# A change to a kernel

A Trainium2 kernel in Tile. Each change is traced through the code before it is run; then its result is given, and at the end why.

## The inputs

From the reference program:

~~~python
D_MODEL = 1024
BATCH = 1
SEQ = 1024
DEPTH = 2
DEC_BATCH = 1
DEC_SEQ = 32
PAST_LEN = 256
CHUNK = 64
N_A_LAYERS = DEPTH // 2
N_B_LAYERS = DEPTH - N_A_LAYERS
A_EXPAND = 128
A_HEADS = D_MODEL // A_EXPAND
A_DK = A_EXPAND
A_DV = D_MODEL // A_HEADS
B_HEAD_DIM = 64
B_Q_HEADS = D_MODEL // B_HEAD_DIM
B_KV_HEADS = 4
B_GROUP = B_Q_HEADS // B_KV_HEADS
WINDOW = 128
WIN_CHUNKS = WINDOW // CHUNK
D_FF = -(-8 * D_MODEL // (3 * 256)) * 256
ROPE_THETA = 10000.0
NORM_EPS = 1e-6
kernel_name = "hgrn2_yoco_swa_sink_stream_step"
F32 = jnp.float32
_drawn_inputs = setup_inputs
def setup_inputs(seed: int = 0) -> dict:
    key = jax.random.key(seed)
    ks = jax.random.split(key, 24)
    nrm = jax.random.normal
    D = D_MODEL
    QW = B_Q_HEADS * B_HEAD_DIM
    KVW = B_KV_HEADS * B_HEAD_DIM
    return {
        "x_prompt": nrm(ks[0], (BATCH, SEQ, D), F32),
        "x_sample": nrm(ks[1], (DEC_BATCH, DEC_SEQ, D), F32),
        "state_hgrn": 0.5 * nrm(ks[2], (N_A_LAYERS, DEC_BATCH, A_HEADS, A_DK, A_DV), F32),
        "cache_k": nrm(ks[3], (DEC_BATCH, WINDOW, B_KV_HEADS, B_HEAD_DIM), F32),
        "cache_v": nrm(ks[4], (DEC_BATCH, WINDOW, B_KV_HEADS, B_HEAD_DIM), F32),
        "norm_mix_pre": 1.0 + 0.05 * nrm(ks[5], (DEPTH, D), F32),
        "norm_mix_post": 1.0 + 0.05 * nrm(ks[6], (DEPTH, D), F32),
        "norm_ffn_pre": 1.0 + 0.05 * nrm(ks[7], (DEPTH, D), F32),
        "norm_ffn_post": 1.0 + 0.05 * nrm(ks[8], (DEPTH, D), F32),
        "w_ffn_in": nrm(ks[9], (DEPTH, D, 2 * D_FF), F32) * D ** -0.5,
        "w_ffn_out": nrm(ks[10], (DEPTH, D_FF, D), F32) * D_FF ** -0.5,
        "w_a_in": nrm(ks[11], (N_A_LAYERS, D, 4 * D), F32) * D ** -0.5,
        "a_lower_bound": 0.1 * nrm(ks[12], (DEPTH, D), F32),
        "a_out_norm": 1.0 + 0.05 * nrm(ks[13], (N_A_LAYERS, A_HEADS, A_DV), F32),
        "w_a_out": nrm(ks[14], (N_A_LAYERS, D, D), F32) * D ** -0.5,
        "kv_norm": 1.0 + 0.05 * nrm(ks[15], (D,), F32),
        "w_kv": nrm(ks[16], (D, 2 * KVW), F32) * D ** -0.5,
        "w_b_q": nrm(ks[17], (N_B_LAYERS, D, QW), F32) * D ** -0.5,
        "b_sinks": 0.5 * nrm(ks[18], (N_B_LAYERS, B_Q_HEADS), F32),
        "w_b_out": nrm(ks[19], (N_B_LAYERS, QW, D), F32) * QW ** -0.5,
    }
def setup_inputs(seed=0):
    import zlib
    import numpy as np
    out = dict(_drawn_inputs(seed))
    spreads = {}
    factors = {'b_sinks': 8.0}
    for name, (base, spread) in spreads.items():
        noise = np.random.default_rng([zlib.crc32(name.encode()), seed]).standard_normal(out[name].shape)
        drawn = base * np.exp(spread * noise) if base else spread * noise
        out[name] = __import__('jax').numpy.asarray(drawn.astype(out[name].dtype))
    for name, factor in factors.items():
        out[name] = (out[name] * factor).astype(out[name].dtype)
    return out
~~~

## The kernel

This version passes the check below. Parts that the changes do not touch are left out, as marked.

~~~python
import numpy as np
from contextlib import ExitStack, nullcontext
import concourse.bass as bass
import concourse.bacc as bacc
import concourse.tile as tile
from concourse import bass_utils, mybir
F32 = mybir.dt.float32
F32R = mybir.dt.float32r
BF16 = mybir.dt.bfloat16
I32 = mybir.dt.int32
U8 = mybir.dt.uint8
AF = mybir.ActivationFunctionType
ALU = mybir.AluOpType
AX = mybir.AxisListType
PSUM = bass.MemoryType.PSUM
D = 1024
KT = 8
NP = 1024
NS = 32
NT = NP + NS
BL = [(0, 384), (384, 384), (768, 288)]
NB = 3
EPS = 1e-6
NF = 22
FBLK = [2, 4, 4, 4, 4, 4]
NEG = -1.0e38
PV = {n: 8 * i for i, n in enumerate(
    ["mix_pre0", "mix_post0", "ffn_pre0", "ffn_post0", "mix_pre1", "mix_post1", "ffn_pre1", "ffn_post1",
     "kv", "a_out", "lb0", "lb1"])}
def _masks():
    s = np.arange(128)[:, None]
    m = np.zeros((128, 704), np.float32)
    def level(group, unit, off, cols):
        w = 0
        for G in range(128 // group):
            for (b, delta) in cols:
                for i in range(unit):
                    t = G * group + b * unit + i
                    ok = (s // group == G) & ((s % group) // unit == b - delta)
                    m[:, off + w] = ok[:, 0]
                    w += 1
        return off + w
    o = level(4, 1, 0, [(0, 0), (1, 0), (2, 0), (3, 0), (1, 1), (2, 1), (3, 1), (2, 2), (3, 2), (3, 3)])
    rest = [(1, 1), (2, 1), (3, 1), (2, 2), (3, 2), (3, 3)]
    o = level(16, 4, o, rest)
    o = level(64, 16, o, rest)
    assert o == 704
    return m
def build(nc, tc, I, O, dbg=None):
    ctx = ExitStack()
    dbg = dbg or {}
    mult, add, sub, mn = ALU.mult, ALU.add, ALU.subtract, ALU.min
    cp = ctx.enter_context(tc.tile_pool(name="cp", bufs=1))
    xp = ctx.enter_context(tc.tile_pool(name="xp", bufs=1))
    tp = ctx.enter_context(tc.tile_pool(name="tp", bufs=1))
    pm = ctx.enter_context(tc.tile_pool(name="pm", bufs=4, space=PSUM))
    wp = ctx.enter_context(tc.tile_pool(name="wp", bufs=1))
    def pool(name, side="left"):
        p = tc.tile_pool(name=name, bufs=1, reuse_waits="tile", side=side)
        return p, p.__enter__()
    def close(p):
        p.__exit__(None, None, None)
    def tt(tag, bufs):
        return tp.tile([128, 384], F32, tag=tag, name=tag, bufs=bufs)
    def mmps():
        return pm.tile([128, 512], F32, tag="mm", name="mm")
    def tmp(bufs=4):
        return tp.tile([128, 384], F32, tag="tmp", name="tmp", bufs=bufs)
    ident = cp.tile([128, 128], F32, name="ident")
    nc.sync.dma_start(ident, I["ident"])
    pv = cp.tile([128, 96], F32, name="pv")
    nc.sync.dma_start(pv, I["pv"])
    ones = cp.tile([128, 128], F32, name="ones")
    nc.vector.memset(ones, 1.0)
    def pcol(name, k):
        c = PV[name] + k
        return pv[:, c:c + 1]
    def wunit(src, scale=None, lo=None):
        st = wp.tile([128, 1024], F32, tag="wst", name="wst", bufs=2)
        nc.sync.dma_start(st, src)
        wh = wp.tile([128, 1024], F32R, tag="wh", name="wh", bufs=4)
        wl = wp.tile([128, 1024], F32R, tag="wl", name="wl", bufs=4)
        if scale is not None:
            name, k0 = scale
            for k in range(4):
                s = slice(k * 256, k * 256 + 256)
                nc.scalar.activation(st[:, s], st[:, s], AF.Copy, scale=pcol(name, k0 + k))
        nc.scalar.copy(wh, st)
        (lo or nc.vector).tensor_tensor(wl, st, wh.bitcast(F32), sub)
        return wh, wl
    def wpair(arr, i, scale=None, lo=None):
        return [wunit(arr[2 * i + k], None if scale is None else (scale, 4 * k), lo) for k in range(2)]
    last_mm = [None]
    def mm_fm(ps, W, units, col, ah, al, nk=4, width=256, k_off=0):
        n = len(units) * nk * 3
        i = 0
        for u, (wh, wl) in enumerate(units):
            for k in range(nk):
                c = k * width + col
                h, l = wh[:, c:c + 128], wl[:, c:c + 128]
                a, b = ah(k_off + u * nk + k), al(k_off + u * nk + k)
                for (w, x) in ((h, a), (h, b), (l, a)):
                    last_mm[0] = nc.tensor.matmul(ps[:, :W], w, x, start=i == 0, stop=i == n - 1)
                    i += 1
    def mm_tm(ps, rows, units, xh, xl, t0):
        n = 24
        i = 0
        for u, (wh, wl) in enumerate(units):
            for k in range(4):
                h, l = wh[:, k * 256:k * 256 + 256], wl[:, k * 256:k * 256 + 256]
                kt = u * 4 + k
                a, b = xh[:, kt, t0:t0 + rows], xl[:, kt, t0:t0 + rows]
                for (x, w) in ((a, h), (b, h), (a, l)):
                    last_mm[0] = nc.tensor.matmul(ps[:rows, :256], x, w, start=i == 0, stop=i == n - 1)
                    i += 1
    def after_dense():
        return nullcontext() if last_mm[0] is None else tc.issue_after(last_mm[0].ins)
    def newton(dst, ss, n, cnt, wtag):
        v = tp.tile([128, n], F32, tag=wtag + "v", name="nv", bufs=2)
        t = tp.tile([128, n], F32, tag=wtag + "t", name="nt", bufs=2)
        nc.vector.tensor_scalar(v, ss, 1.0 / cnt, EPS, mult, add)
        nc.vector.tensor_scalar(dst.bitcast(I32), v.bitcast(I32), -0.5, float(0x5f3759df), mult, add)
        nc.vector.tensor_scalar(v, v, -0.5, None, mult)
        for _ in range(3):
            nc.vector.tensor_tensor(t, dst, dst, mult)
            nc.vector.tensor_tensor(t, t, v, mult)
            nc.vector.scalar_tensor_tensor(dst, t, 1.5, dst, add, mult)
    def newacc(b):
        acc = tt("acc", 3)
        if BL[b][1] < 384:
            nc.gpsimd.memset(acc[:, BL[b][1]:], 1.0)
        return acc
    def sq_acc(acc, W, src, first):
        if first:
            nc.scalar.activation(acc[:, :W], src, AF.Square)
        else:
            q = tmp()
            nc.scalar.activation(q[:, :W], src, AF.Square)
            nc.gpsimd.tensor_tensor(acc[:, :W], acc[:, :W], q[:, :W], add)
    def rstd(acc, r):
        ps = mmps()
        with after_dense():
            for j in range(3):
                nc.tensor.matmul(ps[:, j:j + 1], acc[:, j * 128:(j + 1) * 128], ones[:, 0:1], start=True, stop=True)
        newton(r, ps[:, 0:3], 3, D, "n3")
    def rbcast(dst, r, W):
        dm = tt("dm", 1).rearrange("p (a b) -> p a b", a=3)
        nc.vector.tensor_tensor(dm, ident.unsqueeze(1).broadcast_to([128, 3, 128]),
                                r.unsqueeze(2).broadcast_to([128, 3, 128]), mult)
        ps = mmps()
        with after_dense():
            nc.tensor.matmul(ps[:, :W], ones, dm.rearrange("p a b -> p (a b)")[:, :W], start=True, stop=True)
        nc.scalar.copy(dst[:, :W], ps[:, :W])
    def newx(b):
        W = BL[b][1]
        xh = xp.tile([128, KT, W], F32R, tag=f"xh{b}", name=f"xh{b}")
        xl = xp.tile([128, KT, W], F32R, tag=f"xl{b}", name=f"xl{b}")
        return xh, xl
    def put_x(b, k, src, xs, wname):
        W = BL[b][1]
        xh, xl = xs
        if wname is None:
            nc.scalar.copy(xh[:, k, :], src)
            nc.vector.tensor_tensor(xl[:, k, :], src, xh[:, k, :].bitcast(F32), sub)
        else:
            nc.scalar.activation(xh[:, k, :], src, AF.Copy, scale=pcol(wname, k))
            nc.vector.scalar_tensor_tensor(xl[:, k, :], src, pcol(wname, k), xh[:, k, :].bitcast(F32), mult, sub)
    def prenorm(b, acc):
        W = BL[b][1]
        r = cp.tile([128, 3], F32, tag=f"rt{b}", name=f"rt{b}")
        rstd(acc, r)
        rb = cp.tile([128, W], F32, tag=f"rb{b}", name=f"rb{b}")
        rbcast(rb, r, W)
        return r, rb
    def postnorm(b, mix, acc, w2, xold, wnext, spill, yout, done):
        W = BL[b][1]
        r2 = tp.tile([128, 3], F32, tag="r2", name="r2", bufs=2)
        rstd(acc, r2)
        yield
        rb2 = tt("rb2", 1)
        rbcast(rb2, r2, W)
        yield
        if yout is None:
            xs = newx(b)
            nacc = newacc(b)
        dst = spill if yout is None else yout
        for k in range(KT):
            xo = tt("xo", 2)
            nc.sync.dma_start(xo[:, :W], xold[:, k, :])
            t = tmp()
            nc.vector.scalar_tensor_tensor(t[:, :W], mix(k), pcol(w2, k), rb2[:, :W], mult, mult)
            nc.vector.tensor_tensor(xo[:, :W], t[:, :W], xo[:, :W], add)
            if yout is None:
                put_x(b, k, xo[:, :W], xs, wnext)
                sq_acc(nacc, W, xo[:, :W], k == 0)
            nc.sync.dma_start(dst[:, k, :], xo[:, :W])
        if yout is None:
            done(xs, None, None)
            yield
            r = cp.tile([128, 3], F32, tag=f"rt{b}", name=f"rt{b}")
            rstd(nacc, r)
            yield
            rb = cp.tile([128, W], F32, tag=f"rb{b}", name=f"rb{b}")
            rbcast(rb, r, W)
            done(xs, r, rb)
    def ffn(L, nx, post, wmix, w2, xold, wnext, spill, yout, res):
        gpc, gp = pool(f"fg{L}")
        gs = {}
        wu = {}
        def fin_mm(j, b):
            if j not in wu:
                wu[j] = wpair(I[f"wfi{L}"], j)
                gs[j] = (gp.tile([128, NT], F32R, tag="gh", name="gh", bufs=5),
                         gp.tile([128, NT], F32R, tag="gl", name="gl", bufs=5))
            W = BL[b][1]
            xh, xl = nx[b][0]
            pa, pb = mmps(), mmps()
            mm_fm(pa, W, wu[j], 0, lambda k: xh[:, k, :], lambda k: xl[:, k, :])
            mm_fm(pb, W, wu[j], 128, lambda k: xh[:, k, :], lambda k: xl[:, k, :])
            return pa, pb
        def fin_ev(j, b, pa, pb):
            c0, W = BL[b]
            rb = nx[b][2]
            gh, gl = gs[j]
            ta, tb = tmp(), tmp()
            nc.vector.tensor_tensor(ta[:, :W], pa[:, :W], rb[:, :W], mult)
            nc.scalar.activation(ta[:, :W], ta[:, :W], AF.Silu)
            nc.vector.tensor_tensor(tb[:, :W], pb[:, :W], rb[:, :W], mult)
            nc.vector.tensor_tensor(tb[:, :W], tb[:, :W], ta[:, :W], mult)
            nc.scalar.copy(gh[:, c0:c0 + W], tb[:, :W])
            nc.vector.tensor_tensor(gl[:, c0:c0 + W], tb[:, :W], gh[:, c0:c0 + W].bitcast(F32), sub)
        def fin(j, b):
            fin_ev(j, b, *fin_mm(j, b))
        fin(0, 0)
        fin(0, 1)
        next(post)
        fin(1, 0)
        next(post)
        next(post)
        fin(1, 1)
        ps = fin_mm(0, 2)
        for _ in post:
            pass
        fin_ev(0, 2, *ps)
        fin(1, 2)
        close(wmix)
        mpc, mp = pool(f"fm{L}", "right")
        mix = mp.tile([128, KT, NT], F32, tag="mix", name="mix")
        lu = {}
        def fout(fi, blocks, accs=None, units=None):
            f = FBLK[fi]
            w = 1024 // f
            base = sum(FBLK[:fi])
            for u in units or range(f):
                if accs is None or u not in lu:
                    lu[u] = wunit(I[f"wfo{L}"][base + u])
                unit = lu[u]
                for m in range(w // 128):
                    k = u * (w // 128) + m
                    for b in blocks:
                        c0, W = BL[b]
                        ps = mmps()
                        mm_fm(ps, W, [unit], m * 128, lambda q: gs[base + q][0][:, c0:c0 + W],
                              lambda q: gs[base + q][1][:, c0:c0 + W], nk=f, width=w)
                        dst = mix[:, k, c0:c0 + W]
                        if fi == 0:
                            nc.scalar.copy(dst, ps[:, :W])
                        else:
                            nc.vector.tensor_tensor(dst, dst, ps[:, :W], add)
                        if accs is not None:
                            if k == 0:
                                accs[b] = newacc(b)
                            sq_acc(accs[b], W, dst, k == 0)
        j = 2
        for fi in range(1, len(FBLK)):
            lu.clear()
            for q in range(FBLK[fi]):
                for b in range(NB):
                    fin(j, b)
                if q == 0:
                    fout(fi - 1, range(NB))
                j += 1
        accs = {}
        lu.clear()
        last = len(FBLK) - 1
        def tail(b):
            c0, W = BL[b]
            def done(*r):
                res[b] = r
            return postnorm(b, lambda k: mix[:, k, c0:c0 + W], accs[b], w2, xold[b], wnext,
                            None if spill is None else spill[b], None if yout is None else yout[b], done)
        fout(last, [0], accs)
        ts = {}
        def step(b):
            if b not in ts:
                ts[b] = tail(b)
            next(ts[b], None)
        for b in (1, 2):
            fout(last, [b], accs, [0])
            step(b - 1)
            fout(last, [b], accs, [1, 2])
            step(b - 1)
            step(b - 1)
            fout(last, [b], accs, [3])
        close(gpc)
        if yout is None:
            yield
        step(2)
        yield
        step(2)
        step(2)
        close(mpc)
        for b in (0, 1, 2):
            yield
            step(b)
            yield
            step(b)
    xs0d = [tc.dram_tile([128, KT, W], F32, name=f"xsa{b}") for b, (_, W) in enumerate(BL)]
    xs1d = [tc.dram_tile([128, KT, W], F32, name=f"xsb{b}") for b, (_, W) in enumerate(BL)]
    xs2d = [tc.dram_tile([128, KT, W], F32, name=f"xsc{b}") for b, (_, W) in enumerate(BL)]
    xin = [I[f"x{b}"] for b in range(NB)]
    V, KE = nc.vector, nc.gpsimd
    xs, rts, rbs = [None] * NB, [None] * NB, [None] * NB
    lb = cp.tile([128, 8], F32, name="lb")
    oml = cp.tile([128, 8], F32, name="oml")
    l0, l1 = pv[:, PV["lb0"]:PV["lb0"] + 8], pv[:, PV["lb1"]:PV["lb1"] + 8]
    mx = cp.tile([128, 8], F32, name="mx")
    e0 = cp.tile([128, 8], F32, name="e0")
    e1 = cp.tile([128, 8], F32, name="e1")
    V.tensor_tensor(mx, l0, l1, ALU.max)
    V.tensor_tensor(e0, l0, mx, sub)
    V.tensor_tensor(e1, l1, mx, sub)
    nc.scalar.activation(e0, e0, AF.Exp)
    nc.scalar.activation(e1, e1, AF.Exp)
    V.tensor_tensor(e1, e0, e1, add)
    V.reciprocal(e1, e1)
    V.tensor_tensor(lb, e0, e1, mult)
    V.tensor_scalar(oml, lb, -1.0, 1.0, mult, add)
    mbc, mb = pool("mb0", "right")
    omix, os = {}, [None] * NB
    nx = [None] * NB
    def outproj(b, arr, pre, w2, xold, wnext, spill):
        W = BL[b][1]
        oh, ol = os[b]
        mix = mb.tile([128, KT, 384], F32, tag="mixb", name="mixb", bufs=1)
        acc = newacc(b)
        for k in range(KT):
            if k % 2 == 0:
                units = wpair(arr, k // 2, scale=pre)
            ps = mmps()
            mm_fm(ps, W, units, (k % 2) * 128, lambda q: oh[:, q, :], lambda q: ol[:, q, :])
            nc.scalar.copy(mix[:, k, :W], ps[:, :W])
            sq_acc(acc, W, mix[:, k, :W], k == 0)
            yield
        def done(*r):
            nx[b] = r
        yield from postnorm(b, lambda k: mix[:, k, :W], acc, w2, xold[b], wnext, spill[b], None, done)
    def go(g, n=1):
        for _ in range(n):
            next(g, None)
    with tc.tile_pool(name="hp", bufs=1) as hp, \
            tc.tile_pool(name="hps", bufs=1, space=PSUM) as hps:
        def ht(tag, bufs=2):
            return hp.tile([128, 384], F32, tag=tag, name=tag, bufs=bufs)
        def xload(b, mid=None):
            W = BL[b][1]
            xs[b] = newx(b)
            acc = newacc(b)
            for k in range(KT):
                if k == 4 and mid is not None:
                    mid()
                xo = tt("xo", 2)
                nc.sync.dma_start(xo[:, :W], xin[b][:, k, :])
                put_x(b, k, xo[:, :W], xs[b], "mix_pre0")
                sq_acc(acc, W, xo[:, :W], k == 0)
            yield
            r = rts[b] = cp.tile([128, 3], F32, tag=f"rt{b}", name=f"rt{b}")
            rstd(acc, r)
            yield
            rb = rbs[b] = cp.tile([128, W], F32, tag=f"rb{b}", name=f"rb{b}")
            rbcast(rb, r, W)
        first_units = [wunit(I["wfq"][0])]
        xl0 = xload(0, lambda: first_units.append(wunit(I["wfq"][1])))
        next(xl0)
        msk = hp.tile([128, 704], U8, name="msk")
        for c in (0, 352):
# ... lines 387 to 389 left out
        NAT = 6
        atp = [hp.tile([128, 128], F32, name=f"atp{i}") for i in range(NAT)]
        ats = hp.tile([32, 32], F32, name="ats")
# ... lines 393 to 396 left out
        state = [hp.tile([128, 128], F32, name=f"state{h}") for h in range(8)]
        def vproj(p, b):
            units = wpair(I["wi"], p, lo=None)
            W = BL[b][1]
            vt = vts[p, b] = hp.tile([128, 3, 256], F32, tag="vt", name="vt", bufs=2)
            for jl in range(3):
                rows = min(128, W - jl * 128)
                ps = mmps()
                mm_tm(ps, rows, units, xs[b][0], xs[b][1], jl * 128)
                nc.scalar.activation(vt[:rows, jl, :], ps[:rows, :256], AF.Copy, scale=rts[b][:rows, jl:jl + 1])
        def gproj(p, b):
            units = wpair(I["wg"], p, lo=None)
            W = BL[b][1]
            ro = hp.tile([128, 6], F32, tag="ro", name="ro", bufs=2)
            newton(ro, ssq[p, b], 6, 128, "n6")
            for jl in range(3):
                rows = min(128, W - jl * 128)
                ps = mmps()
                mm_tm(ps, rows, units, xs[b][0], xs[b][1], jl * 128)
                sg = hp.tile([128, 256], F32, tag="sg", name="sg", bufs=2)
                rc = rts[b][:rows, jl:jl + 1]
# ... lines 418 to 423 left out
        def stage_a(h, b):
            W = BL[b][1]
            Wp = 384 if W == 384 else 320
            units = first_units if h == b == 0 else wpair(I["wfq"], h, lo=None)
            xh, xl = xs[b]
            c = dict(h=h, b=b, W=W, Wp=Wp)
            c["F"] = Ft = ht("F", 1)
            c["K"] = Kt = ht("K")
            c["XX"] = XX = hp.tile([128, 96, 10], F32, tag="XX", name="XX", bufs=2)
# ... lines 433 to 435 left out
            pf = mmps()
            mm_fm(pf, W, units, 0, lambda k: xh[:, k, :], lambda k: xl[:, k, :])
            pq_ = mmps()
            mm_fm(pq_, W, units, 128, lambda k: xh[:, k, :], lambda k: xl[:, k, :])
            if h == b == 0:
                for _ in xl0:
# ... lines 442 to 452 left out
            V.tensor_tensor(XX[:, :W // 4, 0:4], t[:, :W].rearrange("p (g i) -> p g i", i=4),
                            t2[:, :W].rearrange("p (g i) -> p g i", i=4), mult)
            return c
        def stage_b(c):
            Wp = c["Wp"]
            Ft, Kt, XX = c["F"], c["K"], c["XX"]
            W4, W16, G = Wp // 4, Wp // 16, Wp // 64
            c["YY"] = YY = hp.tile([128, 24, 28], F32, tag="YY", name="YY", bufs=1)
            c["ZZ"] = ZZ = hp.tile([128, 6, 112], F32, tag="ZZ", name="ZZ", bufs=1)
            c["K4"], c["K16"], c["K64"], c["Q64"] = K4, K16, K64, Q64 = ht("K4"), ht("K16", 1), ht("K64"), ht("Q64")
            SF = hp.tile([128, 96, 2], F32, tag="SF", name="SF", bufs=1)
            D4 = hp.tile([128, 96], F32, tag="D4", name="D4", bufs=1)
            D16 = hp.tile([128, 24], F32, tag="D16", name="D16", bufs=1)
            c["D64"] = D64 = hp.tile([128, 6], F32, tag="D64", name="D64", bufs=2)
            def suffix(Dv, n):
                KE.tensor_tensor(SF[:, :n, 1], Dv[:, :, 2], Dv[:, :, 3], mult)
                KE.tensor_tensor(SF[:, :n, 0], Dv[:, :, 1], SF[:, :n, 1], mult)
            Fv = Ft[:, :Wp].rearrange("p (g i) -> p g i", i=4)
            X = XX[:, :W4]
# ... lines 472 to 474 left out
            Y = YY[:, :W16]
# ... lines 476 to 509 left out
            Z = ZZ[:, :G]
            Zq = Z[:, :, 0:64].rearrange("p g (c b i) -> p g c b i", c=4, b=4)
            level(W16, 4, D4[:, :W4], Y,
                  lambda bb, s: (Zq[:, :, :, bb, :], s.rearrange("p (g c) i -> p g c i", c=4)),
                  K4[:, :Wp], K16[:, :Wp], D16[:, :W16])
            Qv = Q64[:, :Wp].rearrange("p (g c i) -> p g c i", c=4, i=16)
            level(G, 16, D16[:, :W16], Z, lambda bb, s: (Qv[:, :, bb, :], s),
                  K16[:, :Wp], K64[:, :Wp], D64[:, :G])
        def masked(at, rows, n4, n16, n64, p1, p2, p3):
# ... lines 519 to 528 left out
            if n64 == 0:
                V.copy_predicated(at[:, 16:32], msk[:rows, 512:528], p3)
                return
            a = at.rearrange("p (g i) -> p g i", i=64)
            m = msk[:rows, 512:512 + n64 * 96].rearrange("p (g x) -> p g x", x=96)
# ... lines 534 to 536 left out
        def stage_c(c):
            b = c["b"]
            Kt, XX, YY, ZZ, K4, K16, K64, Q64 = (c[n] for n in ("K", "XX", "YY", "ZZ", "K4", "K16", "K64", "Q64"))
            c["n"] = n = 3 if b < 2 else 2
            c["AT"] = []
            for q in range(n):
                pa = hps.tile([128, 512], F32, tag="hsc", name="psA", bufs=2)
                pb = hps.tile([128, 512], F32, tag="hsc", name="psB", bufs=2)
# ... lines 545 to 556 left out
            if b == 2:
                pa = hps.tile([128, 512], F32, tag="hsc", name="psA", bufs=2)
# ... lines 559 to 563 left out
            c["D128"] = D128 = hp.tile([128, 3], F32, tag="D128", name="D128", bufs=2)
# ... lines 565 to 570 left out
        def stage_d(c):
# ... lines 572 to 575 left out
            oraw = o_raw[h, b] = hp.tile([128, 3, 128], F32, tag="oraw", name="oraw", bufs=9)
            if h % 2 == 0:
                ssq[h // 2, b] = hp.tile([128, 6], F32, tag="ssq", name="ssq", bufs=2)
# ... lines 579 to 582 left out
            if b == 2:
                chunks.append((2, 32, ats, c["D64"][:, 4:5]))
                S0 = hp.tile([128, 128], F32, tag="S", name="S", bufs=1)
                nc.sync.dma_start(S0, I["state"][h])
            pt = hps.tile([128, 512], F32, tag="hs", name="pt", bufs=1)
            kT = hp.tile([128, 3, 128], F32, tag="kT", name="kT", bufs=1)
            po = hps.tile([128, 512], F32, tag="po", name="po", bufs=1)
# ... lines 590 to 598 left out
            for (q, rows, _, dcol) in chunks:
                j = 3 * b + q
                S = S0 if j == 8 else state[h]
                pu = hps.tile([128, 512], F32, tag="hs", name="pu", bufs=1)
# ... lines 603 to 617 left out
            for (q, rows, _, _) in chunks:
                jk = hp.tile([128, 128], F32, tag="jk", name="jk", bufs=1)
                nc.scalar.activation(jk[:rows], oraw[:rows, q, :], AF.Square, accum_out=sso[:rows, q:q + 1])
        def oback(b):
            W = BL[b][1]
            oh, ol = os[b] = newx(b)
            for h in range(8):
                pt = hps.tile([128, 512], F32, tag="hsc", name="pgt", bufs=2)
                for jl in range(3):
                    rows = min(128, W - jl * 128)
                    nc.tensor.transpose(pt[:, jl * 128:jl * 128 + rows], o_raw[h, b][:rows, jl, :],
                                        ident[:rows, :rows])
                nc.scalar.copy(oh[:, h, :], pt[:, :W])
                V.tensor_tensor(ol[:, h, :], pt[:, :W], oh[:, h, :].bitcast(F32), sub)
        def op0(b):
            return outproj(b, I["wao"], "a_out", "mix_post0", xin, "ffn_pre0", xs0d)
        OP = [op0(b) for b in range(NB)]
        p1 = p2 = None
        xld = None
        for b in range(NB):
            fill = {h: [] for h in range(8)}
            for p in range(4):
                fill[2 * p].append(lambda p=p, b=b: vproj(p, b))
                if p < 3:
                    fill[2 * p + 3].append(lambda p=p, b=b: gproj(p, b))
            if b > 0:
                fill[1].append(lambda b=b: (gproj(3, b - 1), oback(b - 1)))
                o = OP[b - 1]
                for h in (2, 3, 4):
                    fill[h].append(lambda o=o: go(o, 2))
                if b == 1:
                    fill[6].append(lambda o=o: go(o, 2))
            if b == 2:
                for h, n in ((0, 1), (1, 2), (4, 1), (5, 1)):
                    fill[h].insert(0, lambda n=n: go(OP[0], n))
            for h in range(8):
                c = stage_a(h, b)
                if p2 is not None:
                    stage_d(p2)
                for f in fill[h]:
                    f()
                if p1 is not None:
                    stage_c(p1)
                stage_b(c)
                p2, p1 = p1, c
                if xld is not None:
                    go(xld)
                if b + 1 < NB and h == 3:
                    xld = xload(b + 1)
                    go(xld)
        o = OP[1]
        stage_d(p2)
        go(o)
        stage_c(p1)
        go(o)
        stage_d(p1)
        go(o)
        gproj(3, 2)
        go(o, 2)
        oback(2)
    post = OP[2]
    for i in range(8):
        go(post)
        if i in (3, 7):
            go(OP[1])
    def run(g):
        for _ in g or ():
            pass
    res = [None] * NB
    f0 = ffn(0, nx, post, mbc, "ffn_post0", xs0d, None, xs1d, None, res)
    next(f0)
    apc, ap = pool("ap")
    kbs, kds, vts, cosin = [None] * NB, [None] * NB, [None] * 9, [None] * NB
    xs, rts, rbs = [None] * NB, [None] * NB, [None] * NB
    def take(b):
        xs[b], rts[b], rbs[b] = res[b]
    def split_v(vf, rows, vt):
        vv = vf[:rows].rearrange("p (g d) -> p g d", g=4)
        nc.scalar.copy(vt[:rows, :, 0:64], vv)
        nc.vector.tensor_tensor(vt[:rows, :, 64:128], vv, vt[:rows, :, 0:64].bitcast(F32), sub)
        return vt
    def rope(b, units, res):
        W = BL[b][1]
        xh, xl = xs[b]
        pA = mmps()
        mm_fm(pA, W, units, 0, lambda k: xh[:, k, :], lambda k: xl[:, k, :])
        yield
        pB = mmps()
        mm_fm(pB, W, units, 128, lambda k: xh[:, k, :], lambda k: xl[:, k, :])
        if cosin[b] is None:
            yield
            c0 = BL[b][0]
            cosin[b] = [ap.tile([128, 384], F32, tag=t, name=t, bufs=1) for t in ("cosr", "sinr")]
            for t, n in zip(cosin[b], ("cos", "sin")):
                nc.sync.dma_start(t[:, :W], I[n][:, c0:c0 + W])
                nc.gpsimd.tensor_tensor(t[:, :W], t[:, :W], rbs[b][:, :W], mult)
        cosr, sinr = cosin[b]
        a = ap.tile([128, 2, 384], F32, tag="ra", name="ra", bufs=1)
# ... lines 716 to 721 left out
        nc.gpsimd.tensor_tensor(a[:, 1, :W], a[:, 1, :W], t2[:, :W], add)
        res.append(a)
    def kproj(b):
        c0, W = BL[b]
        r = []
        yield from rope(b, wpair(I["wk"], 0, scale="kv", lo=None), r)
        a = r[0]
        kd = kds[b] = tc.dram_tile([4, 2, 32, W], F32, name=f"kd{b}")
        for hf in range(2):
            nc.sync.dma_start(kd[:, hf], a[:, hf, :W])
        kb = kbs[b] = ap.tile([128, 4, 512], F32, tag="kb", name="kb", bufs=2)
        for du in range(2):
            rs = slice(du * 64, du * 64 + 64)
            if b > 0:
                nc.sync.dma_start(kb[rs, :, 0:128], kds[b - 1].rearrange("g hf r t -> (hf r) g t")[:, :, 256:384])
            nc.sync.dma_start(kb[rs, :, 128:128 + W], kd.rearrange("g hf r t -> (hf r) g t"))
        if b == 2:
            nc.sync.dma_start(O["kp"], a[:, :, 128:256])
            nc.sync.dma_start(O["ks"][:, :, 96:128], a[:, :, 256:288])
    def vproj1(b):
        W = BL[b][1]
        xh, xl = xs[b]
        units = wpair(I["wv"], 0, scale="kv", lo=None)
        for jl in range(3):
            rows = min(128, W - jl * 128)
            ps = mmps()
            mm_tm(ps, rows, units, xh, xl, jl * 128)
            yield
            vf = tmp()[:, :256]
            nc.scalar.activation(vf[:rows], ps[:rows, :256], AF.Copy, scale=rts[b][:rows, jl:jl + 1])
            j = 3 * b + jl
            if j == 7:
                nc.sync.dma_start(O["vp"], vf)
            if j == 8:
                nc.sync.dma_start(O["vs"][96:128, :], vf[:32])
            vts[j] = split_v(vf, rows, ap.tile([128, 4, 128], F32R, tag="vt", name="vt", bufs=6))
            if jl < 2:
                yield
    take(0)
    gk, gv = kproj(0), vproj1(0)
    go(gk)
    go(f0)
    go(gk)
    go(f0)
    go(f0)
    go(gv)
    go(f0)
    take(0)
    go(gk)
    go(gv)
    ap2c, ap2 = pool("ap2")
    mbc, mb = pool("mb1", "right")
    omix, os = {}, [None] * NB
    nx = [None] * NB
    with tc.tile_pool(name="aps", bufs=1, space=PSUM, reuse_waits="tile") as aps:
        nsink = ap2.tile([128, 16], F32, name="nsink")
        nc.sync.dma_start(nsink, I["sinks"])
        nc.vector.tensor_scalar(nsink, nsink, -1.0, None, mult)
        mkf = tmp()
        nc.sync.dma_start(mkf, I["mk"])
        mk = ap2.tile([128, 384], BF16, name="mk")
        nc.vector.tensor_copy(mk, mkf)
        kc = ap2.tile([128, 4, 128], F32, name="kc")
        nc.sync.dma_start(kc, I["ckd"])
        vcf = tmp()[:, :256]
        nc.sync.dma_start(vcf, I["cv"])
        vc = split_v(vcf, 128, ap2.tile([128, 4, 128], F32R, name="vc"))
        nc.sync.dma_start(O["ks"][:, :, 0:96], I["ckf"][:, :, 32:128])
        nc.sync.dma_start(O["vs"][0:96, :], I["cv"][32:128, :])
        qts = {}
        def qproj(b, g):
            W = BL[b][1]
            r = []
            yield from rope(b, wpair(I["wq"], g, scale="mix_pre1", lo=None), r)
            a = r[0]
            qd = tc.dram_tile([2, 2, 2, 32, W], F32, name=f"qd{b}_{g}")
            for hf in range(2):
                nc.sync.dma_start(qd[:, :, hf].rearrange("pi pr r t -> (pi pr) r t"), a[:, hf, :W])
            qt = ap2.tile([128, 2, W], F32, tag="qt", name="qt", bufs=4)
            nc.sync.dma_start(qt, qd.rearrange("pi pr hf r t -> (pr hf r) pi t"))
            qts[b, g] = qt
        def att_s(b, g, jl):
            j = 3 * b + jl
            samp = j == 8
            rows = 32 if samp else 128
            qs = slice(jl * 128, jl * 128 + rows)
            kb = kbs[b]
# ... lines 809 to 812 left out
            elif j == 0:
                keys, vals, lo, kend = [(kb, 128, 128)], [(vts[0], 128)], 128, 256
            else:
                keys, vals, lo, kend = [(kb, jl * 128, 256)], [(vts[j - 1], 128), (vts[j], 128)], 0, 256
            rm = ap2.tile([128, 4], F32, tag="rm", name="rm", bufs=2)
            pss = []
            for pr in range(2):
                ps = aps.tile([128, 512], F32, tag="sc", name="sc", bufs=2)
                pvw = ps.rearrange("p (h k) -> p h k", h=2)
                rsl = slice(pr * 64, pr * 64 + 64)
                for pi in range(2):
                    lhs = qts[b, g][rsl, pi, qs]
                    off = lo
                    for (kt_, k0, n) in keys:
                        nc.tensor.matmul(pvw[:rows, pi, off:off + n], lhs, kt_[rsl, g, k0:k0 + n],
                                         start=pi == 0 and off == lo, stop=samp, skip_group_check=True)
                        off += n
                if not samp:
                    if lo == 0:
                        nc.tensor.matmul(pvw[:, :, 0:64], mk[rsl, 0:128], mk[rsl, 128:256], start=False,
# ... lines 833 to 837 left out
            ng = ap2.tile([128, 4], F32, tag="ng", name="ng", bufs=2)
            es = ap2.tile([128, 4], F32, tag="es", name="es", bufs=2)
            rs = ap2.tile([128, 4], F32, tag="rs", name="rs", bufs=2)
# ... lines 841 to 843 left out
            P = ap2.tile([128, 4, 256], F32, tag="P", name="P", bufs=2)
# ... lines 845 to 850 left out
            for hh in range(4):
                nc.vector.tensor_scalar(P[:rows, hh, lo:kend], P[:rows, hh, lo:kend], rs[:rows, hh:hh + 1], None, mult)
            return dict(b=b, g=g, rows=rows, qs=qs, vals=vals, lo=lo, P=P)
        def att_t(c):
            rows, P = c["rows"], c["P"]
            N = 4 * rows
            off = c["lo"]
            c["pt"] = []
            for (vt, n) in c["vals"]:
                ptp = aps.tile([128, 512], F32, tag="ptp", name="ptp", bufs=1)
# ... lines 861 to 864 left out
                pth = ap2.tile([128, 512], F32R, tag="pth", name="pth", bufs=2)
                ptl = ap2.tile([128, 512], F32R, tag="ptl", name="ptl", bufs=2)
# ... lines 867 to 869 left out
        def att_v(c):
            rows, g, qs, vals = c["rows"], c["g"], c["qs"], c["vals"]
            N = 4 * rows
            oh, ol = os[c["b"]]
            pav = aps.tile([128, 512], F32, tag="pav", name="pav", bufs=1)
            for i, ((vt, n), (pth, ptl)) in enumerate(zip(vals, c["pt"])):
                nc.tensor.matmul(pav[:, :N], vt[:n, g, :], pth[:n, :N], start=i == 0, stop=False)
                nc.tensor.matmul(pav[:, :N], vt[:n, g, :], ptl[:n, :N], start=False, stop=i == len(vals) - 1)
            pw = pav[:, :N].rearrange("p (pi pr q) -> p pi pr q", pi=2, pr=2)
            ot = tmp()[:, :256].rearrange("p (a q) -> p a q", a=2)
            nc.scalar.copy(ot[0:64, :, :rows], pw[64:128, :, 0, :])
            nc.scalar.copy(ot[64:128, :, :rows], pw[0:64, :, 1, :])
            nc.vector.tensor_tensor(ot[0:64, :, :rows], ot[0:64, :, :rows], pw[0:64, :, 0, :], add)
            nc.vector.tensor_tensor(ot[64:128, :, :rows], ot[64:128, :, :rows], pw[64:128, :, 1, :], add)
            nc.scalar.copy(oh[:, 2 * g:2 * g + 2, qs], ot[:, :, :rows])
            nc.vector.tensor_tensor(ol[:, 2 * g:2 * g + 2, qs], ot[:, :, :rows],
                                    oh[:, 2 * g:2 * g + 2, qs].bitcast(F32), sub)
        def op1(b):
            return outproj(b, I["wbo"], None, "mix_post1", xs1d, "ffn_pre1", xs2d)
        go(gv, 4)
        gq = [qproj(0, g) for g in range(4)]
        for g in range(4):
            go(gq[g])
            if g < 2:
                go(f0)
            go(gq[g])
            if g < 2:
                go(f0)
        go(f0)
        K, Vp, Q = {}, {}, {}
        for b in (1, 2):
            take(b)
            K[b], Vp[b] = kproj(b), vproj1(b)
            Q[b] = [qproj(b, g) for g in range(4)]
        OP = [op1(b) for b in range(NB)]
        plan = {0: {}, 1: {}, 2: {}}
        k, v, q = K[1], Vp[1], Q[1]
        plan[0] = {0: [(k, 1)], 1: [(k, 2)], 2: [(v, 2)], 3: [(v, 2)], 4: [(v, 2)], 5: [(q[0], 1)], 6: [(q[0], 1)],
                   7: [(q[1], 1)], 8: [(q[1], 1)], 9: [(q[2], 1)], 10: [(q[2], 1)], 11: [(q[3], 1)], 12: [(q[3], 1)]}
        k, v, q, o = K[2], Vp[2], Q[2], OP[0]
        plan[1] = {0: [(k, 1), (k, 2)], 1: [(o, 1)], 2: [(v, 4)], 3: [(v, 2), (o, 1)], 4: [(q[0], 1), (o, 1)],
                   5: [(q[0], 1), (o, 1)], 6: [(o, 1)], 7: [(q[1], 1), (o, 1)], 8: [(q[1], 1), (o, 1)],
                   9: [(q[2], 1), (o, 1)], 10: [(q[2], 1)], 11: [(o, 1), (q[3], 1)], 12: [(q[3], 1)]}
        p, o = OP[0], OP[1]
        plan[2] = {0: [(p, 2)], 1: [(o, 1)], 2: [(o, 1)], 3: [(o, 1)], 4: [(p, 1)], 5: [(o, 1), (p, 1)], 6: [(o, 1)],
                   7: [(o, 1)], 8: [(o, 1)], 9: [(o, 1)], 10: [], 11: [(o, 1)], 12: [(o, 2)]}
        for b in range(NB):
            os[b] = newx(b)
            prev = None
            for u in range(13):
                if prev is not None:
                    att_t(prev)
                c = att_s(b, u // 3, u % 3) if u < 12 else None
                for f, n in plan[b][u]:
                    go(f, n)
                if prev is not None:
                    att_v(prev)
                prev = c
        post = OP[2]
        for i in range(8):
            go(post)
            if i in (3, 7):
                go(OP[1])
    close(ap2c)
    close(apc)
    run(ffn(1, nx, post, mbc, "ffn_post1", xs2d, None, None, [O[f"y{b}"] for b in range(NB)], [None] * NB))
    ctx.close()
def _units(w, groups):
    k, _ = w.shape
    out = []
    for cols in groups:
        sub = w[:, cols].reshape(k // 512, 4, 128, 256)
        out.append(sub.transpose(0, 2, 1, 3).reshape(k // 512, 128, 1024))
    return np.ascontiguousarray(np.concatenate(out, 0))
def _fout_units(w):
    out = []
    k = 0
    for f in FBLK:
        width = 1024 // f
        blk = w[k * 128:(k + f) * 128].reshape(f, 128, f, width)
        out.append(blk.transpose(2, 1, 0, 3).reshape(f, 128, 1024))
        k += f
    return np.ascontiguousarray(np.concatenate(out, 0))
def pack(inp):
    g = {k: np.asarray(v) for k, v in inp.items()}
    x = np.concatenate([g["x_prompt"][0], g["x_sample"][0]], 0)
    xt = x.T.reshape(KT, 128, NT).transpose(1, 0, 2)
    A = {f"x{b}": np.ascontiguousarray(xt[:, :, c0:c0 + W]) for b, (c0, W) in enumerate(BL)}
# ... lines 958 to 970 left out
    for L in range(2):
        A[f"wfi{L}"] = _units(g["w_ffn_in"][L],
                              [np.concatenate([j * 128 + r(128), 2816 + j * 128 + r(128)]) for j in range(NF)])
        A[f"wfo{L}"] = _fout_units(g["w_ffn_out"][L])
    vecs = []
    for L in range(2):
# ... lines 977 to 999 left out
    A["cos"] = np.ascontiguousarray(np.tile(np.cos(ang).astype(np.float32), (4, 1)))
    A["sin"] = np.ascontiguousarray(np.tile(np.sin(ang).astype(np.float32), (4, 1)))
    return A
OUTS = {**{f"y{b}": (128, KT, W) for b, (_, W) in enumerate(BL)},
        "st_p": (8, 128, 128), "st_s": (8, 128, 128), "kp": (128, 2, 128), "ks": (128, 2, 128),
        "vp": (128, 256), "vs": (128, 256)}
def unpack(R):
    y = np.concatenate([R[f"y{b}"] for b in range(NB)], 2).transpose(1, 0, 2).reshape(D, NT).T
    def kk(a):
        return np.ascontiguousarray(a.reshape(4, 32, 2, 128).transpose(3, 0, 2, 1).reshape(1, 128, 4, 64))
    return (np.ascontiguousarray(y[:NP])[None], np.ascontiguousarray(y[NP:])[None],
            R["st_p"][None, None], R["st_s"][None, None],
            kk(R["kp"]), R["vp"].reshape(1, 128, 4, 64), kk(R["ks"]), R["vs"].reshape(1, 128, 4, 64))
def kernel(**inputs):
    A = pack(inputs)
    nc = bacc.Bacc("TRN2", target_bir_lowering=False, num_devices=1)
    I = {k: nc.dram_tensor("in_" + k, v.shape, mybir.dt.from_np(v.dtype), kind="ExternalInput").ap()
         for k, v in A.items()}
    O = {k: nc.dram_tensor("out_" + k, s, F32, kind="ExternalOutput").ap() for k, s in OUTS.items()}
    with tile.TileContext(nc) as tc:
        build(nc, tc, I, O)
    r = bass_utils.run_bass_kernel_spmd(nc, [{"in_" + k: v for k, v in A.items()}], core_ids=[0])
    return unpack({k: r.results[0]["out_" + k] for k in OUTS})
~~~

## The check

Each version is built for the chip and then run in the instruction-level simulator with its race detector on. The run must end, and the outputs must be finite and agree with the reference within bounds. A version can fail by a data race, a semaphore race, a deadlock, NaN or inf, wrong values, a read of memory that it has not written, or a refusal by the build. The simulator fills memory that was never written with NaN and refuses most reads of bytes that still belong to an earlier tile. Tile gives a tile its slot at its first write; tiles of one tag take their slots in the order in which the code first writes them, while other ready work may be reordered; a deadlock over slots is found when the kernel is built. The race detector takes semaphore waits and drains, with what follows from them, as order. Queue order serves between TensorE's matmuls and transposes, except in the row-tile case below; on another engine it does not order a compute instruction's write after an earlier compute instruction's read, whatever the distance. It also counts as data races, when nothing orders them, two engines on one PSUM bank and 32-partition quadrant, reads included; two matmuls from different row tiles of one tiling mode into one bank and quadrant; and two Pool instructions in which different Q7 cores both read or both write the same 16 partitions, the cores being counted from each operand's start partition. A wait on an engine's compute instruction covers its earlier compute instructions. Most reads of SBUF or PSUM bytes last written under another tensor's name are refused, padding included.

## Change 1, to the kernel above

~~~diff
--- before.py
+++ after.py
@@ -210,6 +210,7 @@
         def fin_mm(j, b):
             if j not in wu:
                 wu[j] = wpair(I[f"wfi{L}"], j)
+            if j not in gs:
                 gs[j] = (gp.tile([128, NT], F32R, tag="gh", name="gh", bufs=5),
                          gp.tile([128, NT], F32R, tag="gl", name="gl", bufs=5))
             W = BL[b][1]
@@ -246,15 +247,14 @@
         close(wmix)
         mpc, mp = pool(f"fm{L}", "right")
         mix = mp.tile([128, KT, NT], F32, tag="mix", name="mix")
-        lu = {}
-        def fout(fi, blocks, accs=None, units=None):
+        last = len(FBLK) - 1
+        accs, ts = {}, {}
+        def fout(fi, blocks):
             f = FBLK[fi]
             w = 1024 // f
             base = sum(FBLK[:fi])
-            for u in units or range(f):
-                if accs is None or u not in lu:
-                    lu[u] = wunit(I[f"wfo{L}"][base + u])
-                unit = lu[u]
+            for u in range(f):
+                unit = wunit(I[f"wfo{L}"][base + u])
                 for m in range(w // 128):
                     k = u * (w // 128) + m
                     for b in blocks:
@@ -267,41 +267,39 @@
                             nc.scalar.copy(dst, ps[:, :W])
                         else:
                             nc.vector.tensor_tensor(dst, dst, ps[:, :W], add)
-                        if accs is not None:
+                        if fi == last:
                             if k == 0:
                                 accs[b] = newacc(b)
                             sq_acc(accs[b], W, dst, k == 0)
+                if fi == last and u == 1 and blocks[0] > 0:
+                    step(blocks[0] - 1)
+        def step(b):
+            if b not in ts:
+                c0, W = BL[b]
+                def done(*r):
+                    res[b] = r
+                ts[b] = postnorm(b, lambda k: mix[:, k, c0:c0 + W], accs[b], w2, xold[b], wnext,
+                                 None if spill is None else spill[b], None if yout is None else yout[b], done)
+            next(ts[b], None)
         j = 2
-        for fi in range(1, len(FBLK)):
-            lu.clear()
+        for fi in range(1, last):
             for q in range(FBLK[fi]):
                 for b in range(NB):
                     fin(j, b)
                 if q == 0:
                     fout(fi - 1, range(NB))
                 j += 1
-        accs = {}
-        lu.clear()
-        last = len(FBLK) - 1
-        def tail(b):
-            c0, W = BL[b]
-            def done(*r):
-                res[b] = r
-            return postnorm(b, lambda k: mix[:, k, c0:c0 + W], accs[b], w2, xold[b], wnext,
-                            None if spill is None else spill[b], None if yout is None else yout[b], done)
-        fout(last, [0], accs)
-        ts = {}
-        def step(b):
-            if b not in ts:
-                ts[b] = tail(b)
-            next(ts[b], None)
-        for b in (1, 2):
-            fout(last, [b], accs, [0])
-            step(b - 1)
-            fout(last, [b], accs, [1, 2])
-            step(b - 1)
-            step(b - 1)
-            fout(last, [b], accs, [3])
+        for b in range(NB):
+            for q in range(FBLK[last]):
+                wu.pop(j + q, None)
+                fin(j + q, b)
+                if b == 0 and q == 0:
+                    fout(last - 1, range(NB))
+                if b > 0 and q in (0, 1, 3):
+                    step(b - 1)
+                if b > 0 and q == 1:
+                    step(b - 1)
+            fout(last, [b])
         close(gpc)
         if yout is None:
             yield
@@ -310,11 +308,10 @@
         step(2)
         step(2)
         close(mpc)
-        for b in (0, 1, 2):
-            yield
-            step(b)
-            yield
-            step(b)
+        yield
+        step(2)
+        yield
+        step(2)
     xs0d = [tc.dram_tile([128, KT, W], F32, name=f"xsa{b}") for b, (_, W) in enumerate(BL)]
     xs1d = [tc.dram_tile([128, KT, W], F32, name=f"xsb{b}") for b, (_, W) in enumerate(BL)]
     xs2d = [tc.dram_tile([128, KT, W], F32, name=f"xsc{b}") for b, (_, W) in enumerate(BL)]
@@ -761,13 +758,9 @@
     gk, gv = kproj(0), vproj1(0)
     go(gk)
     go(f0)
-    go(gk)
-    go(f0)
-    go(f0)
+    go(gk, 2)
     go(gv)
     go(f0)
-    take(0)
-    go(gk)
     go(gv)
     ap2c, ap2 = pool("ap2")
     mbc, mb = pool("mb1", "right")
@@ -890,12 +883,9 @@
         gq = [qproj(0, g) for g in range(4)]
         for g in range(4):
             go(gq[g])
-            if g < 2:
+            if g in (1, 2):
                 go(f0)
             go(gq[g])
-            if g < 2:
-                go(f0)
-        go(f0)
         K, Vp, Q = {}, {}, {}
         for b in (1, 2):
             take(b)
@@ -911,8 +901,8 @@
                    5: [(q[0], 1), (o, 1)], 6: [(o, 1)], 7: [(q[1], 1), (o, 1)], 8: [(q[1], 1), (o, 1)],
                    9: [(q[2], 1), (o, 1)], 10: [(q[2], 1)], 11: [(o, 1), (q[3], 1)], 12: [(q[3], 1)]}
         p, o = OP[0], OP[1]
-        plan[2] = {0: [(p, 2)], 1: [(o, 1)], 2: [(o, 1)], 3: [(o, 1)], 4: [(p, 1)], 5: [(o, 1), (p, 1)], 6: [(o, 1)],
-                   7: [(o, 1)], 8: [(o, 1)], 9: [(o, 1)], 10: [], 11: [(o, 1)], 12: [(o, 2)]}
+        plan[2] = {0: [(p, 2)], 1: [], 2: [(o, 1)], 3: [], 4: [(o, 1), (p, 1)], 5: [(p, 1)], 6: [(o, 1)],
+                   7: [], 8: [(o, 1)], 9: [], 10: [(o, 1)], 11: [], 12: [(o, 1)]}
         for b in range(NB):
             os[b] = newx(b)
             prev = None
@@ -925,11 +915,13 @@
                 if prev is not None:
                     att_v(prev)
                 prev = c
+        go(OP[1], 2)
         post = OP[2]
         for i in range(8):
             go(post)
-            if i in (3, 7):
-                go(OP[1])
+            if i in (0, 3, 7):
+                go(OP[1], 2 if i == 3 else 1)
+        go(OP[1])
     close(ap2c)
     close(apc)
     run(ffn(1, nx, post, mbc, "ffn_post1", xs2d, None, None, [O[f"y{b}"] for b in range(NB)], [None] * NB))
~~~

### Trace

1. Hunks, in order.
- `fin_mm`: `gs[j]` gets its own guard, so weights can be reloaded without new `gh`/`gl` tiles (bufs=5).
- `fout`: drops `lu`, `accs`, `units`. It tests `fi == last` and calls `step(blocks[0] - 1)` after u == 1.
- `step` moves up. The last group (j = 18..21) now runs block by block, with `wu.pop` and steps in between.
- End of `ffn`: two yields with `step(2)` instead of six.
- Top level: fewer `go(f0)`, and `go(gk, 2)`; no second `take(0)`.
- q loop: `go(f0)` only at g = 1, 2.
- `plan[2]`: OP[1] gets fewer turns. After the loop come `go(OP[1], 2)`, then turns at i = 0, 3 (two), 7, then one more. This touches tags `mixb` (bufs=1), `mm` (4), `tmp` (4), `acc` (3).

2. Which j enters the last group? The loop `for fi in range(1, last)` covers fi = 1..4 with four q each, so j = 2 + 16 = 18. `fout(5, ...)` has base = 2+4+4+4+4 = 18. The indices agree, and 21 is the last of NF = 22.

3. Do the `gh`/`gl` slots suffice? Before the last group, tiles 14..17 are live. `fin(18, 0)` takes the fifth slot, and `fout(4, range(3))` then reads 14..17 for all blocks. `fin(19, 0)` follows and takes tile 14's slot after its last reader. In the middle trip b = 1, `wu.pop(18)` reloads the weights, while `if j not in gs` keeps the tile and writes columns 384:768. `fout(5, [0])` reads only columns 0:384, written by then. In the last trip, columns 768:1056 are written before `fout(5, [2])`. Every column is written before it is read.

4. Is `xh0` overwritten while `fin` still needs it? `postnorm` has four yields when `yout is None`, so it takes five turns; `newx(b)` comes in turn three. In pass b = 1, q=0 gives turn 1, q=1 gives turns 2 and 3, q=3 gives turn 4, and `fout` at u == 1 gives turn 5. All `fin(., 0)` are already traced, and pass 1 reads `nx[1]`. `rt0`/`rb0` are renewed in turns 4 and 5, likewise after the last read for block 0. Pass b = 2 does the same for block 1. With `yout` set, three turns end the generator and `next(..., None)` tolerates the rest. No old operand is lost.

5. Do closures pick up a wrong block? `c0, W` and `b` are locals of the particular `step` call that creates the generator. `accs[b]` is filled by `fout(last, [b])` before the first `step(b)`. `step` is defined before any `fout` call. This closes.

6. Count of f0 turns. `next(f0)` stops after `close(gpc)`, with res[0] and res[1] complete. The next turn does step(2) #1. The following turn does #2 and #3 and `close(mpc)`. Then #4, then #5: four more are needed. The code gives two before `pool("mb1", "right")`, so the right-hand pool is closed in time, and two at g = 1, 2. `take(2)` comes after that and finds a full tuple.

7. gk and gv turns. `kproj(0)` yields after pA and again because `cosin[0] is None`; 1 + 2 = 3 turns finish it, and `rbs[0]` is already set by the first `take(0)`. gv gets 2 + 4 = 6 turns, which matches five yields plus the end. Units: two for gk and two for gv fit in four `wh` slots, and f0 now loads none in between.

8. OP turns. `outproj` yields eight times for k, then `postnorm` four times: thirteen turns. OP[0]: 9 in `plan[1]`, then 2 + 1 + 1 in `plan[2]` = 13. OP[1]: u = 2, 4, 6, 8, 10, 12 gives 6; `go(OP[1], 2)` makes 8; i = 0 makes 9; i = 3 makes 11; i = 7 makes 12; the last makes 13. The totals are complete.

9. Totals do not settle when `mixb` passes from one block to the next. The tile is `mb.tile([128, KT, 384], F32, tag="mixb", ..., bufs=1)`. Its last reader is `mix(k)` in `postnorm`'s loop, which runs in turn 11. OP[0] to OP[1]: OP[0] reaches 9 + 2 = 11 at u = 0 of `plan[2]`, and OP[1] starts at u = 2. This is in order.

10. OP[1] to OP[2]: is OP[1] at turn 11 when OP[2] starts? Before the change, `plan[2]` gave OP[1] 9 + 2 = 11 turns. Now it stands at 8, just past its k = 7 yield. At i = 0, `go(post)` traces OP[2]'s `nc.scalar.copy(mix[:, k, :W], ps[:, :W])` for k = 0, the first write of a second `mixb` tile. That write must wait for OP[1]'s tile to be released, and its reads are traced only at i = 3.

11. Can the scheduler run OP[1]'s turns 9 to 11 ahead, since other ready work may be reordered? They need slots of shared tags, and each tag is first written in code order.
- `tmp`: at i = 1, OP[2]'s `sq_acc` with k = 1 does `q = tmp()` and `nc.scalar.activation(q[:, :W], src, AF.Square)`, where src is OP[2]'s mix. This first write cannot happen until the new mix has its slot. OP[1]'s turn 11 uses `t = tmp()` in the very instruction that reads `mix(k)`, and it stands later in code, so it must follow q's first write. The cycle is: OP[2] mix slot → OP[1] mix read → t → q → OP[2] mix.
- `mm`: OP[2]'s k = 0, 1, 2, 3 each hold one PSUM tile until their copy into mix, which is blocked. OP[1]'s `rstd` at i = 0 uses one slot and frees it after `newton`, and k = 3 takes it. All four are then held when turn 10's `rbcast` calls `mmps()`, whose result turn 11 needs. This is a second cycle.
Neither depends on timing or on engine choice.

12. Other places: `newacc(2)` takes a third acc slot by its memset, while OP[1]'s acc and later nacc fit in three. os[1]'s `xh1` has its last read at k = 7, before turn 11 renews it. Neither adds a fault. The left-out lines of `att_s`, `att_t`, `rope` hold no `mixb` use visible in this order and do not bear on the cycle.

13. Weighing: the reworked `ffn` closes on every count. The fault is the interleaving after the attention loop, where OP[2]'s single-buffered mix is begun three turns before OP[1] has read its own. The wait is circular on every schedule and is found while the kernel is built, before any value is computed. The forecast is a deadlock over slots.

Verdict before the run: it deadlocks (chance of passing: 3 in 100).

### Result

The version deadlocked.

~~~text
DeadlockException: Deadlock detected!
Tile xo_20820 (needed by I-20821, InstDMACopy from kernel.py::189) is waiting for a slot of tag 'xo' (without tag= or offset=, a tile's tag is its name) of pool 'tp' (bufs=2); all of that tag's slots are held by xo_20800, xo_20809.
Tile mixb_20631 (needed by I-20671, InstTensorCopy from kernel.py::349) is waiting for a slot of tag 'mixb' (without tag= or offset=, a tile's tag is its name) of pool 'mb1' (bufs=1); all of that tag's slots are held by mixb_19744.
Tile mm_20794 (needed by I-20795, InstMatmult from kernel.py::152) is waiting for a slot of tag 'mm' (without tag= or offset=, a tile's tag is its name) of pool 'pm' (bufs=4); all of that tag's slots are held by mm_20646, mm_20692, mm_20733, mm_20762.
Tile wst_21206 (needed by I-21207, InstDMACopy from kernel.py::80) is waiting for a slot of tag 'wst' (without tag= or offset=, a tile's tag is its name) of pool 'wp' (bufs=2); all of that tag's slots are held by wst_21057, wst_21063.
Tile wh_21059 (needed by I-21061, InstTensorCopy from kernel.py::88) is waiting for a slot of tag 'wh' (without tag= or offset=, a tile's tag is its name) of pool 'wp' (bufs=4); all of that tag's slots are held by wh_20888, wh_20894, wh_20958, wh_20964.
If the tiles on a line above must be live at the same time, raise bufs= for their tag or give some of them another tag.
  line 1011, in kernel: with tile.TileContext(nc) as tc:
~~~

## Trying a fix

Steps 10 and 11 found it: mixb_20631 is OP[2]'s k = 0 write, and mixb_19744 is OP[1]'s mix. The four held mm tiles block mm_20794, the tile of OP[1]'s rbcast. OP[1] needs eleven turns, not eight, before OP[2] begins.

~~~diff
--- before.py
+++ after.py
@@ -916,11 +916,10 @@
                     att_v(prev)
                 prev = c
-        go(OP[1], 2)
+        go(OP[1], 5)
         post = OP[2]
         for i in range(8):
             go(post)
-            if i in (0, 3, 7):
-                go(OP[1], 2 if i == 3 else 1)
-        go(OP[1])
+            if i in (3, 7):
+                go(OP[1])
     close(ap2c)
     close(apc)
~~~

OP[1] now has 6 + 5 = 11 turns before OP[2] starts, so every read of its mix precedes the next mixb write. Turns 12 and 13 come at i = 3 and 7, as in the passing kernel, and complete nx[1] before ffn(1). No tile or pool is added. The remaining risk is a second fault in the reworked ffn that this deadlock hid; the recounted slots and turns there agree. Chance of passing: 91 in 100.

The patched version passed the check.

The run confirms that the patched version builds and passes, so the reworked `ffn` hid no second fault from the check; it was not run on a chip. "OP[1] needs eleven turns" is too strong: by the same counting, nine turns, with the next two at i = 0, would leave OP[2] holding one of four `mm` slots and no `tmp` tile of OP[2] ahead of turn 11. The patch is a cure. It keeps the new `plan[2]` and gives up placing turns 9 to 11 among OP[2]'s turns.

## Why change 1 failed

The rule, from the stated slot rule and the message: a held slot is freed only by its tile's last use, and later tiles of the tag queue behind. A first write to `mixb` placed before the old tile's last read is therefore circular once that read needs a slot that comes free, or comes up in its tag's order, only after the blocked write. Before the change OP[1] had made its last mix read when OP[2] started, which kept these lines free of it.

On a chip. The build stops while the instructions are being ordered, so no program exists and nothing reaches a chip.

The trace in hindsight. The forecast was right, and steps 10 and 11 decided it. The `tmp` cycle of step 11 follows from the rule on first-write order, but the message lists no `tmp` wait and so does not confirm it. Step 13 words the fault as OP[2]'s mix being begun "three turns before" the read. An early start alone is not the fault; the slots taken in between are. Step 12 partly rests on left-out lines. The patched version's result settles the doubts over `gh`/`gl`, `f0`, `gk` and `gv` for the check, since it leaves their code unchanged.

To carry over. When generator turns are rescheduled around a `bufs=1` tile, count the turns to the old tile's last read and count every shared slot, here `mm` and `tmp`, that the new owner takes in between. An early start can build only where it leaves the old owner enough slots and puts no first write that waits for the `bufs=1` tile ahead of the old owner's in a shared tag; starting after the last read avoids the question.
